# A change to a kernel

A Trainium2 kernel in Tile for eight cores. Each change is traced through the code before it is run; then its result is given, and at the end why.

## The inputs

From the reference program:

~~~python
D_MODEL = 1024
BATCH = 1
SEQ = 512
DEPTH = 1
ATTN_HEAD_DIM = 64
ATTN_Q_HEADS = 16
ATTN_KV_HEADS = 2
ATTN_GROUP = ATTN_Q_HEADS // ATTN_KV_HEADS
ATTN_WIDTH = ATTN_Q_HEADS * ATTN_HEAD_DIM
ATTN_KV_WIDTH = ATTN_KV_HEADS * ATTN_HEAD_DIM
WINDOW = 128
ATTN_BLOCK = 128
HGRN_EXPAND = 128
HGRN_HEADS = D_MODEL // HGRN_EXPAND
HGRN_K = HGRN_EXPAND
HGRN_V = D_MODEL // HGRN_HEADS
HGRN_KEY_WIDTH = HGRN_HEADS * HGRN_K
HGRN_WIDTH = HGRN_HEADS * HGRN_V
CHUNK = 64
FFN_HIDDEN = -(-(8 * D_MODEL) // (3 * 256)) * 256
EPS = 1e-6
NEG_INF = -1e30
IN_SPLITS = (ATTN_WIDTH, ATTN_KV_WIDTH, ATTN_KV_WIDTH,
             HGRN_KEY_WIDTH, HGRN_KEY_WIDTH, HGRN_WIDTH, HGRN_WIDTH,
             D_MODEL, D_MODEL)
IN_WIDTH = sum(IN_SPLITS)
kernel_name = "hybrid_swa_sink_hgrn2_gated_block"
_drawn_inputs = setup_float32
def setup_float32(seed: int = 0) -> dict:
    key = jax.random.key(0)
    ks = jax.random.split(key, 20)
    D, F = D_MODEL, FFN_HIDDEN
    nrm = lambda k, shape, fan_in: jax.random.normal(k, shape, jnp.float32) * fan_in ** -0.5
    gain = lambda k, shape: 1.0 + 0.05 * jax.random.normal(k, shape, jnp.float32)
    return {
        "x": jax.random.normal(ks[0], (BATCH, SEQ, D), jnp.float32),
        "norm_mix_g": gain(ks[1], (DEPTH, D)),
        "w_in": nrm(ks[2], (DEPTH, D, IN_WIDTH), D),
        "b_in": 0.01 * jax.random.normal(ks[3], (DEPTH, IN_WIDTH), jnp.float32),
        "attn_sinks": 0.5 * jax.random.normal(ks[4], (DEPTH, ATTN_Q_HEADS), jnp.float32),
        "hgrn_lb_logits": gain(ks[5], (DEPTH + 1, HGRN_KEY_WIDTH)),
        "hgrn_norm_g": gain(ks[6], (DEPTH, HGRN_WIDTH)),
        "w_branch_attn": nrm(ks[7], (DEPTH, ATTN_WIDTH, D), ATTN_WIDTH),
        "w_branch_hgrn": nrm(ks[8], (DEPTH, HGRN_WIDTH, D), HGRN_WIDTH),
        "w_out": nrm(ks[9], (DEPTH, D, D), D),
        "norm_ffn_g": gain(ks[10], (DEPTH, D)),
        "w_ffn_gate": nrm(ks[11], (DEPTH, D, F), D),
        "w_ffn_up": nrm(ks[12], (DEPTH, D, F), D),
        "w_ffn_down": nrm(ks[13], (DEPTH, F, D), F),
        "norm_final_g": gain(ks[14], (D,)),
    }
def setup_float32(seed=0):
    import zlib
    import numpy as np
    out = dict(_drawn_inputs(seed))
    spreads = {}
    factors = {'b_in': 5.456, 'attn_sinks': 8.0, 'hgrn_lb_logits': 8.0, 'hgrn_norm_g': 3.5}
    for name, (base, spread) in spreads.items():
        noise = np.random.default_rng([zlib.crc32(name.encode()), seed]).standard_normal(out[name].shape)
        drawn = base * np.exp(spread * noise) if base else spread * noise
        out[name] = __import__('jax').numpy.asarray(drawn.astype(out[name].dtype))
    for name, factor in factors.items():
        out[name] = (out[name] * factor).astype(out[name].dtype)
    return out
def setup_inputs():
    return {k: jnp.asarray(v).astype(jnp.bfloat16) for k, v in setup_float32(0).items()}
~~~

## The kernel

This version passes the check below.

~~~python
from concourse import mybir
import concourse.bass as bass
BF = mybir.dt.bfloat16
F32 = mybir.dt.float32
U8 = mybir.dt.uint8
ACTF = mybir.ActivationFunctionType
OP = mybir.AluOpType
AX = mybir.AxisListType
EPS = 1e-6
LNEXP = "natural_log_exp_and_others"
NEG = -1e30
def input_shard_spec():
    ax = ("core_a", "core_b", "hbm")
    return {
        "w_ffn_gate": (None, None, ax),
        "w_ffn_up": (None, None, ax),
        "w_ffn_down": (None, ax, None),
        "hgrn_lb_logits": (None, ax),
        "hgrn_norm_g": (None, ax),
        "attn_sinks": (None, ax),
        "norm_ffn_g": (None, ax),
    }
def kernel(tc, ins, outs):
    nc = tc.nc
    V, S, P, T = nc.vector, nc.scalar, nc.gpsimd, nc.tensor
    G = [list(range(8))]
    ET = mybir.EngineType
    with (
        tc.sbuf_pool(name="sb", bufs=1) as sb,
        tc.sbuf_pool(name="wk", bufs=2) as wk,
        tc.psum_pool(name="psA", bufs=6) as psA,
        tc.psum_pool(name="psB", bufs=2) as psB,
        tc.manual_schedule(engines={ET.Activation, ET.PE, ET.DVE, ET.Pool}),
    ):
        def mm_tile(name, shape=(128, 512)):
            return psA.tile(list(shape), F32, name=name, tag="mm")
        def tp_tile(name):
            return psB.tile([128, 1024], BF, name=name, tag="tp")
        pidg = nc.gpsimd.partition_id()
        xt = [sb.tile([128, 1152], BF, name=f"x{t}", tag=f"x{t}") for t in range(4)]
        xv = ins["x"][0].rearrange("(t p) d -> t p d", p=128)
        for t in range(4):
            nc.sync.dma_start(out=xt[t][:, 0:1024], in_=xv[t])
        pid = nc.sync.partition_id()
        bin_ = ins["b_in"]
        kvo = pidg // 4 * 64
        ident = sb.tile([128, 128], BF, name="ident")
        P.memset(ident[:], 0.0)
        P.affine_select(out=ident[:], in_=ident[:], compare_op=OP.not_equal, fill=1.0, base=0,
                        pattern=[[-1, 128]], channel_multiplier=1)
        rows1 = sb.tile([8, 128], BF, name="rows1")
        rows = sb.tile([11, 128], BF, name="rows")
        rowF = sb.tile([1, 128], BF, name="rowF")
        S.preload_act_table_set(LNEXP)
        S.dma_start(out=rows1[:], in_=ins["norm_mix_g"][0].rearrange("(k p) -> k p", p=128))
        S.dma_start(out=rows[9:11, :], in_=ins["hgrn_lb_logits"][:, :])
        S.dma_start(out=rows[8:9, :], in_=ins["hgrn_norm_g"][:, :])
        b6 = bin_[0, 1280:7424].rearrange("(j c) -> j c", c=1024)
        P.dma_start(out=rows[0:6, :], in_=b6[:, bass.ds(pidg * 128, 128)])
        P.dma_start(out=rows[6:7, :], in_=bin_[:, bass.ds(pidg * 128, 128)])
        P.dma_start(out=rows[7:8, :].rearrange("p (a c) -> p a c", a=2),
                    in_=bin_[:, bass.ds(kvo + 1024, 64)].unsqueeze(1).to_broadcast([1, 2, 64]))
        bv = sb.tile([128, 192], BF, name="bv")
        P.dma_start(out=bv[:, 0:128], in_=bin_[:, bass.ds(pidg * 128 + 3328, 128)].to_broadcast([128, 128]))
        P.dma_start(out=bv[:, 128:192], in_=bin_[:, bass.ds(kvo + 1152, 64)].to_broadcast([128, 64]))
        sinks = sb.tile([128, 2], BF, name="sinks")
        wi = ins["w_in"][0].rearrange("(k p) e -> p k e", p=128)
        def wslice(name, off):
            t = sb.tile([128, 8, 128], BF, name=name, tag=name)
            nc.sync.dma_start(out=t[:], in_=wi[:, :, bass.ds(pid * 128 + off, 128)])
            return t
        def colslice(name, src):
            t = sb.tile([128, 8, 128], BF, name=name)
            nc.sync.dma_start(out=t[:], in_=ins[src][0].rearrange("(k p) e -> p k e", p=128)[:, :, bass.ds(pid * 128, 128)])
            return t
        w_hf = wslice("w_hf", 2304)
        w_hq = wslice("w_hq", 1280)
        w_v = wslice("w_v", 3328)
        w_aq = wslice("w_aq", 0)
        w_kv = sb.tile([128, 8, 2, 128], BF, name="w_kv", tag="w_kv")
        nc.sync.dma_start(out=w_kv[:], in_=wi[:, :, 1024:1280].rearrange("p k (a c) -> p k a c", a=2))
        nc.sync.dma_start(out=sinks[:], in_=ins["attn_sinks"][:, :].to_broadcast([128, 2]))
        nc.sync.dma_start(out=rowF[:], in_=ins["norm_ffn_g"][:, :])
        w_hg = wslice("w_hg", 4352)
        w_gb = wslice("w_gb", 6400)
        w_ga = wslice("w_ga", 5376)
        w_bh = colslice("w_bh", "w_branch_hgrn")
        w_ba = colslice("w_ba", "w_branch_attn")
        xc = sb.tile([128, 4, 128], BF, name="xc")
        nc.sync.dma_start(out=xc[:], in_=ins["x"][0].rearrange("(t p) d -> p t d", p=128)[:, :, bass.ds(pid * 128, 128)])
        w_o = colslice("w_o", "w_out")
        w_g = sb.tile([128, 8, 352], BF, name="w_g")
        w_u = sb.tile([128, 8, 352], BF, name="w_u")
        w_d = sb.tile([128, 3, 1024], BF, name="w_d")
        gfin = sb.tile([64, 256], BF, name="gfin")
        nc.sync.dma_start(out=w_g[:], in_=ins["w_ffn_gate"][0].rearrange("(k p) e -> p k e", p=128))
        nc.sync.dma_start(out=w_u[:], in_=ins["w_ffn_up"][0].rearrange("(k p) e -> p k e", p=128))
        nc.sync.dma_start(out=w_d[:, 0:2, :], in_=ins["w_ffn_down"][0][0:256, :].rearrange("(m p) d -> p m d", p=128))
        nc.sync.dma_start(out=w_d[0:96, 2, :], in_=ins["w_ffn_down"][0][256:352, :])
        nc.sync.dma_start(out=gfin[:], in_=ins["norm_final_g"][:].rearrange("(j f) -> j f", j=4)
                          .unsqueeze(0).to_broadcast([16, 4, 256]))
        warm = sb.tile([128, 512], BF, name="warm")
        V.memset(warm[:], 0.0)
        eps = sb.tile([128, 1], F32, name="eps")
        V.memset(eps[:], EPS)
        wps = mm_tile("wps")
        for i in range(5):
            T.matmul(wps[:], lhsT=warm[:, 0:128], rhs=warm[:], start=True, stop=True)
        kz = sb.tile([128, 2, 512], BF, name="kz", tag="kz")
        V.memset(kz[:], 0.0)
        va = sb.tile([128, 4, 2, 128], BF, name="va", tag="va")
        V.memset(va[:], 0.0)
        ones_m = sb.tile([128, 128], BF, name="ones_m")
        V.memset(ones_m[:], 1.0)
        oneD = sb.tile([128, 128], BF, name="oneD")
        V.memset(oneD[:], 1.0 / 128)
        kvg = pidg // 4 * 64
        rmask = sb.tile([128, 8, 64], F32, name="rmask")
        P.memset(rmask[:], 1.0)
        P.memset(rmask[:, :, 0:1], 0.0)
        v2 = sb.tile([128, 4, 2, 128], BF, name="v2")
        P.memset(v2[:], 0.0)
        aT = sb.tile([128, 4, 128], BF, name="aT")
        P.memset(aT[:], 0.0)
        bvh = sb.tile([128, 64], BF, name="bvh")
        cm = sb.tile([128, 128], BF, name="cm")
        P.memset(cm[:], 1.0)
        P.affine_select(out=cm[:], in_=cm[:], compare_op=OP.is_ge, fill=0.0, base=0,
                        pattern=[[1, 128]], channel_multiplier=-1)
        P.memset(cm[0:64, 64:128], 0.0)
        cmu = sb.tile([128, 4, 128], U8, name="cmu")
        P.tensor_copy(cmu[:], cm[:].unsqueeze(1).to_broadcast([128, 4, 128]))
        g1 = sb.tile([128, 8], F32, name="g1")
        uT = sb.tile([128, 8, 512], BF, name="uT")
        ssq = sb.tile([128, 4], F32, name="ssq")
        rst = sb.tile([128, 4], F32, name="rst")
        dg = sb.tile([128, 4, 128], BF, name="dg")
        rb = sb.tile([128, 512], F32, name="rb")
        rbb = sb.tile([128, 512], BF, name="rbb")
        vec1_ps = mm_tile("vec_ps")
        T.matmul(vec1_ps[:, 0:8], lhsT=rows1[:], rhs=ident[0:8, 0:8], start=True, stop=True)
        tpx = [(psB if q < 2 else psA).tile([128, 2, 512], BF, name="tpx", tag="tp" if q < 2 else "mm")
               for q in range(4)]
        def sq(eng, t):
            j = wk.tile([128, 1024], BF, name="j")
            if eng is S:
                S.activation(j[:], xt[t][:, 0:1024], ACTF.Square, accum_out=ssq[:, t:t + 1])
            else:
                V.scalar_tensor_tensor(j[:], xt[t][:, 0:1024], 1.0, xt[t][:, 0:1024], OP.mult, OP.mult,
                                       accum_out=ssq[:, t:t + 1])
        def xT(t):
            for k in KORD:
                T.transpose(tpx[k // 2][:, k % 2, 128 * t:128 * t + 128], xt[t][:, 128 * k:128 * k + 128], ident[:])
        def evac(k, eng):
            if eng is S:
                S.activation(uT[:, k, :], tpx[k // 2][:, k % 2, :], ACTF.Copy, scale=g1[:, k:k + 1])
            else:
                V.tensor_scalar(uT[:, k, :], tpx[k // 2][:, k % 2, :], g1[:, k:k + 1], None, OP.mult)
        KORD = (2, 3, 0, 1, 6, 7, 4, 5)
        KHF = (2, 3, 0, 1, 6, 4, 7, 5)
        sq(S, 0)
        V.tensor_copy(g1[:], vec1_ps[:, 0:8])
        sq(V, 1)
        sq(S, 2)
        sq(V, 3)
        for t in range(4):
            xT(t)
        vec_ps = mm_tile("vec_ps")
        T.matmul(vec_ps[:, 0:11], lhsT=rows[:], rhs=ident[0:11, 0:11], start=True, stop=True)
        evac(2, S)
        evac(3, S)
        evac(0, V)
        evac(1, V)
        S.activation(rst[:], ssq[:], ACTF.Ln, bias=eps[:], scale=1.0 / 1024)
        S.activation(rst[:], rst[:], ACTF.Exp, scale=-0.5)
        vec = sb.tile([128, 11], F32, name="vec")
        V.tensor_copy(vec[:], vec_ps[:, 0:11])
        dd = sb.tile([128, 2], F32, name="dd")
        V.tensor_tensor(dd[:, 0:1], vec[:, 9:10], vec[:, 10:11], OP.subtract)
        V.tensor_tensor(dd[:, 1:2], vec[:, 10:11], vec[:, 9:10], OP.subtract)
        for t in (0, 1):
            V.tensor_scalar(dg[:, t, :], ident[:], rst[:, t:t + 1], None, OP.mult)
        for t in (2, 3):
            S.activation(dg[:, t, :], ident[:], ACTF.Copy, scale=rst[:, t:t + 1])
        evac(4, V)
        evac(6, S)
        evac(5, V)
        S.activation(dd[:], dd[:], ACTF.Exp, scale=-1.0)
        evac(7, S)
        S.activation(dd[:], dd[:], ACTF.Ln, bias=1.0)
        p_hf = mm_tile("p_hf")
        rb_ps = mm_tile("rb_ps")
        for i, k in enumerate(KHF):
            T.matmul(p_hf[:], lhsT=w_hf[:, k, :], rhs=uT[:, k, :], start=(i == 0), stop=(i == 7))
            if i == 4:
                for t in range(4):
                    T.matmul(rb_ps[:, 128 * t:128 * t + 128], lhsT=ones_m[:], rhs=dg[:, t, :], start=True, stop=True)
        S.activation(rb[:], rb_ps[:], ACTF.Copy)
        lbs = sb.tile([128, 2], F32, name="lbs")
        S.activation(lbs[:], dd[:], ACTF.Exp, scale=-1.0)
        S.activation(rbb[:], rb_ps[:], ACTF.Copy)
        lb, omlb = lbs[:, 0:1], lbs[:, 1:2]
        b_hq = vec[:, 0:1]
        b_aq, b_k = vec[:, 6:7], vec[:, 7:8]
        nvec = sb.tile([128, 6], F32, name="nvec")
        V.tensor_scalar(nvec[:], vec[:, 0:6], -1.0, None, OP.mult)
        hb = sb.tile([128, 6], F32, name="hb")
        V.tensor_scalar(hb[:], vec[:, 0:6], 0.5, None, OP.mult)
        ng2 = sb.tile([128, 1], F32, name="ng2")
        V.tensor_scalar(ng2[:], vec[:, 8:9], 0.5, None, OP.mult)
        def sigmoid(out, e, src, neg_bias):
            S.activation(e, src, ACTF.Exp, bias=neg_bias, scale=-1.0)
            S.activation(e, e, ACTF.Ln, bias=1.0)
            S.activation(out, e, ACTF.Exp, scale=-1.0)
        uNt = [sb.tile([128, 1152], BF, name=f"un{q}", tag=f"x{q}") for q in range(4)]
        uN = [uNt[k // 2][:, 512 * (k % 2):512 * (k % 2) + 512] for k in range(8)]
        nomlb = sb.tile([128, 1], F32, name="nomlb")
        t_hf = sb.tile([128, 512], F32, name="t_hf", tag="b")
        V.tensor_tensor(t_hf[:], p_hf[:], rb[:], OP.mult)
        P.tensor_tensor(uN[6], uT[:, 6, :], rbb[:], OP.mult)
        P.tensor_tensor(uN[7], uT[:, 7, :], rbb[:], OP.mult)
        p_hq = mm_tile("p_hq")
        for k in range(8):
            T.matmul(p_hq[:], lhsT=w_hq[:, k, :], rhs=uT[:, k, :], start=(k == 0), stop=(k == 7))
        sig = sb.tile([128, 512], F32, name="sig", tag="sig")
        sigmoid(sig[:], t_hf[:], t_hf[:], nvec[:, 1:2])
        V.tensor_scalar(nomlb[:], omlb, -1.0, None, OP.mult)
        for k in range(4):
            V.tensor_tensor(uN[k], uT[:, k, :], rbb[:], OP.mult)
        logf = sb.tile([128, 512], F32, name="logf", tag="logf")
        S.activation(logf[:], sig[:], ACTF.Ln, bias=lb, scale=omlb)
        kk_ = sb.tile([128, 512], BF, name="kk", tag="kk")
        P.tensor_scalar(kk_[:], sig[:], nomlb[:], omlb, OP.mult, OP.add)
        t_hq = sb.tile([128, 512], F32, name="t_hq", tag="d")
        V.tensor_tensor(t_hq[:], p_hq[:], rb[:], OP.mult)
        sq_ = sb.tile([128, 512], F32, name="sq", tag="sq")
        sigmoid(sq_[:], sq_[:], t_hq[:], nvec[:, 0:1])
        V.tensor_tensor(uN[4], uT[:, 4, :], rbb[:], OP.mult)
        V.tensor_tensor(uN[5], uT[:, 5, :], rbb[:], OP.mult)
        def proj(name, w, ks=range(8), ps=None):
            if ps is None:
                ps = mm_tile(name)
            for k in ks:
                T.matmul(ps[:], lhsT=w(k), rhs=uN[k], start=(k == 0), stop=(k == 7))
            return ps
        p_vh = mm_tile("p_vh")
        for t in range(4):
            for k in range(8):
                T.matmul(p_vh[:, 128 * t:128 * t + 128], lhsT=uT[:, k, 128 * t:128 * t + 128], rhs=w_v[:, k, :],
                         start=(k == 0), stop=(k == 7))
        vh = sb.tile([128, 4, 128], BF, name="vh")
        def vh_cp(t):
            V.scalar_tensor_tensor(vh[:, t, :], p_vh[:, 128 * t:128 * t + 128], rst[:, t:t + 1], bv[:, 0:128],
                                   OP.mult, OP.add)
        b = sb.tile([128, 512], F32, name="b", tag="b")
        V.tensor_tensor_scan(b[:], rmask[:].rearrange("p a c -> p (a c)"), logf[:], 0.0, OP.mult, OP.add)
        b3 = b[:].rearrange("p (c s) -> p c s", s=64)
        d = sb.tile([128, 8, 64], F32, name="dd_", tag="kz2")
        V.tensor_tensor(d[:], b3, b3[:, :, 31:32].to_broadcast([128, 8, 64]), OP.subtract)
        df = d[:].rearrange("p c s -> p (c s)")
        al = sb.tile([128, 7], F32, name="al")
        V.tensor_tensor(al[:].unsqueeze(2), d[:, 0:7, 63:64], b3[:, 1:8, 31:32], OP.add)
        E1 = sb.tile([128, 512], BF, name="E1", tag="E1")
        E2 = sb.tile([128, 512], BF, name="E2", tag="E2")
        S.activation(E2[:], df, ACTF.Exp, scale=-1.0)
        S.activation(E1[:], df, ACTF.Exp)
        S.activation(al[:], al[:], ACTF.Exp)
        vh_cp(0)
        vh_cp(1)
        kt = sb.tile([128, 512], BF, name="kt")
        qt = sb.tile([128, 512], BF, name="qt")
        V.tensor_tensor(kt[:], kk_[:], E2[:], OP.mult)
        vh_cp(2)
        vh_cp(3)
        w_k = sb.tile([128, 8, 2, 64], BF, name="w_k", tag="w_k")
        w_va = sb.tile([128, 8, 64], BF, name="w_va")
        P.tensor_copy(w_k[:, :, 0, :], w_kv[:, :, 0, bass.ds(kvg, 64)])
        P.tensor_copy(w_k[:, :, 1, :], w_kv[:, :, 0, bass.ds(kvg, 64)])
        P.tensor_copy(v2[0:64, :, 0, :], vh[0:64])
        P.tensor_copy(v2[64:128, :, 1, :], vh[64:128])
        P.tensor_copy(w_va[:], w_kv[:, :, 1, bass.ds(kvg, 64)])
        qs = sb.tile([128, 512], BF, name="qs", tag="qs")
        p_aq = proj("p_aq", lambda k: w_aq[:, k, :])
        wk_ = lambda k: w_k[:, k, :, :].rearrange("p a c -> p (a c)")
        p_k = proj("p_k", wk_, range(3))
        V.scalar_tensor_tensor(qs[:], t_hq[:], b_hq, sq_[:], OP.add, OP.mult)
        kTt = sb.tile([128, 4, 128], BF, name="kTt")
        tp = tp_tile("tpk")
        for p in range(4):
            T.transpose(tp[:, 128 * p:128 * p + 128], kt[:, 128 * p:128 * p + 128], ident[:])
        proj("p_k", wk_, range(3, 6), p_k)
        V.tensor_copy(kTt[:].rearrange("p a c -> p (a c)"), tp[:, 0:512])
        V.tensor_tensor(qt[:], qs[:], E1[:], OP.mult)
        qa = sb.tile([128, 512], BF, name="qa")
        S.activation(qa[:], p_aq[:], ACTF.Identity, bias=b_aq)
        amask = sb.tile([128, 2, 256], BF, name="amask")
        P.memset(amask[:], 0.0)
        P.affine_select(out=amask[:], in_=amask[:], compare_op=OP.is_ge, fill=NEG, base=-1,
                        pattern=[[0, 2], [1, 256]], channel_multiplier=-1)
        P.affine_select(out=amask[:], in_=amask[:], compare_op=OP.is_ge, fill=NEG, base=128,
                        pattern=[[0, 2], [-1, 256]], channel_multiplier=1)
        amask0 = sb.tile([128, 2, 160], BF, name="amask0")
        P.memset(amask0[:], NEG)
        P.tensor_copy(amask0[:, :, 32:160], amask[:, :, 128:256])
        for am in (amask, amask0):
            P.tensor_scalar(am[:, :, 0], sinks[:], 8.0, None, OP.mult)
        oneH = sb.tile([128, 2, 128], BF, name="oneH")
        P.memset(oneH[:], 0.0)
        for hd in range(2):
            P.memset(oneH[:, hd, 64 * hd:64 * hd + 64], 1.0)
        pp = {n: sb.tile([128, 2, 256], BF, name=f"pp{n}") for n in range(4)}
        P.memset(pp[0][:, :, 0:96], 0.0)
        vp = sb.tile([128, 3, 2, 128], BF, name="vp")
        P.tensor_scalar(bvh[:], bv[:, 128:192], 0.5, None, OP.mult)
        selj = sb.tile([128, 4, 16, 4], BF, name="selj")
        sele = sb.tile([128, 2, 16, 4], BF, name="sele")
        bsum = sb.tile([64, 16, 4], F32, name="bsum")
        idf = sb.tile([128, 16], F32, name="idf")
        i4 = sb.tile([64, 16], F32, name="i4")
        sg = sb.tile([128, 512], BF, name="sg")
        gF = sb.tile([128, 1], F32, name="gF")
        ya_t = sb.tile([128, 512], BF, name="ya_t")
        yh = sb.tile([128, 512], BF, name="yh")
        t1 = sb.tile([128, 512], F32, name="t1", tag="sq")
        sga = sb.tile([128, 512], BF, name="sga")
        sgb = sb.tile([128, 512], BF, name="sgb")
        St = sb.tile([128, 7, 128], BF, name="St")
        Tc = sb.tile([128, 7, 128], F32, name="Tc")
        py, po, U, sc, pT, pvs = {}, {}, {}, {}, {}, {}
        def a_score(n):
            k0 = 32 if n == 0 else 1
            nk = 160 if n == 0 else 256
            pss = mm_tile("pss")
            s_ = pss[:, 0:2 * nk].rearrange("p (h k) -> p h k", h=2)
            am = amask0 if n == 0 else amask
            T.matmul(s_[:, :, 0:k0], lhsT=ident[:], rhs=am[:, :, 0:k0], start=True, stop=True)
            T.matmul(s_[:, :, k0:nk], lhsT=ident[:], rhs=am[:, :, k0:nk], start=True, stop=False)
            T.matmul(s_[:, :, k0:nk], lhsT=qa[:, 128 * n:128 * n + 128],
                     rhs=kz[:, :, 128 * (n + 1) - nk + k0:128 * (n + 1)], start=False, stop=True)
            sc[n] = s_
        def a_exp(n):
            nk = 160 if n == 0 else 256
            mx = wk.tile([128, 2], F32, name="mx", bufs=4)
            V.tensor_reduce(mx[:], sc[n], AX.X, OP.max)
            nm = wk.tile([128, 2], F32, name="nm", bufs=4)
            V.tensor_scalar(nm[:], mx[:], -0.125, None, OP.mult)
            for hd in range(2):
                S.activation(pp[n][:, hd, 256 - nk:256], sc[n][:, hd, :], ACTF.Exp, bias=nm[:, hd:hd + 1], scale=0.125)
        def a_tr(n, eng=None):
            tpp = tp_tile("tpp")
            for hd in range(2):
                for kb in range(2):
                    T.transpose(tpp[:, 256 * hd + 128 * kb:256 * hd + 128 * kb + 128],
                                pp[n][:, hd, 128 * kb:128 * kb + 128], ident[:])
            pT[n] = wk.tile([128, 2, 2, 128], BF, name="pT", bufs=4)
            pf = pT[n][:].rearrange("p a b c -> p (a b c)")
            if eng is None:
                V.tensor_copy(pf, tpp[:, 0:512])
            else:
                S.activation(pf, tpp[:, 0:512], ACTF.Copy)
        def a_pv(n):
            h, i0 = n // 2, 128 * (n % 2)
            if n % 2 == 0:
                py[h] = mm_tile("py")
            terms = [(va[:, n, hd, :], hd, 1) for hd in range(2)]
            if n > 0:
                terms += [(vp[:, n - 1, hd, :], hd, 0) for hd in range(2)]
            for i, (v_, hd, kb) in enumerate(terms):
                T.matmul(py[h][:, i0:i0 + 128], lhsT=v_, rhs=pT[n][:, hd, kb, :],
                         start=(i == 0), stop=(i == len(terms) - 1))
            for i in range(4):
                T.matmul(py[h][:, 256 + i0:256 + i0 + 128], lhsT=oneH[:, i // 2, :], rhs=pT[n][:, i // 2, i % 2, :],
                         start=(i == 0), stop=(i == 3))
        def a_norm(h):
            rl = wk.tile([128, 256], F32, name="rl")
            S.activation(rl[:], py[h][:, 256:512], ACTF.Ln)
            S.activation(rl[:], rl[:], ACTF.Exp, scale=-1.0)
            V.tensor_tensor(ya_t[:, 256 * h:256 * h + 256], py[h][:, 0:256], rl[:], OP.mult)
        def va_mm():
            pva = pvs[0] = mm_tile("p_va")
            for t in range(4):
                for k in range(8):
                    T.matmul(pva[:, 64 * t:64 * t + 64], lhsT=uN[k][:, 128 * t:128 * t + 128], rhs=w_va[:, k, :],
                             start=(k == 0), stop=(k == 7))
        def va_cp():
            V.scalar_tensor_tensor(va[:, :, 0, 0:64], pvs[0][:, 0:256].rearrange("p (t c) -> p t c", t=4), 0.5,
                                   bvh[:].unsqueeze(1).to_broadcast([128, 4, 64]), OP.mult, OP.add)
            P.tensor_copy(va[:, :, 1, 64:128], va[:, :, 0, 0:64])
            P.tensor_copy(vp[:], va[:, 0:3])
            P.memset(vp[0:1], 0.0)
        def u_mm(i):
            U[i] = mm_tile("U")
            for p in (2 * i, 2 * i + 1):
                T.matmul(U[i][:, 256 * (p % 2):256 * (p % 2) + 256], lhsT=kTt[:, p, :],
                         rhs=v2[:, p, :, :].rearrange("p a c -> p (a c)"), start=True, stop=True)
        def state(c):
            uc = U[c // 4][:, 128 * (c % 4):128 * (c % 4) + 128]
            if c == 0:
                V.tensor_copy(Tc[:, 0, :], uc)
            else:
                V.scalar_tensor_tensor(Tc[:, c, :], Tc[:, c - 1, :], al[:, c - 1:c], uc, OP.mult, OP.add)
        def state_s(c):
            S.activation(St[:, c, :], Tc[:, c, :], ACTF.Copy, scale=al[:, c:c + 1])
        osq, lr = {}, {}
        def h_out(h):
            po[h] = mm_tile("po")
            for p in (2 * h, 2 * h + 1):
                o0 = 128 * (p % 2)
                T.matmul(po[h][:, o0:o0 + 128], lhsT=vh[:, p, :], rhs=aT[:, p, :], start=True, stop=False)
                for e in range(2):
                    c = 2 * p + e
                    if c == 0:
                        continue
                    T.matmul(po[h][:, o0 + 64 * e:o0 + 64 * e + 64], lhsT=St[:, c - 1, :],
                             rhs=qt[:, 64 * c:64 * c + 64], start=False, stop=(e == 1))
            osq[h] = wk.tile([128, 256], BF, name="osq")
            S.activation(osq[h][:], po[h][:, 0:256], ACTF.Square)
        def h_norm(h):
            sl = slice(256 * h, 256 * h + 256)
            pm = mm_tile("pm")
            T.matmul(pm[:, 0:256], lhsT=oneD[:], rhs=osq[h][:], start=True, stop=True)
            lr = wk.tile([128, 256], F32, name="lr")
            S.activation(lr[:], pm[:, 0:256], ACTF.Ln, bias=eps[:])
            S.activation(lr[:], lr[:], ACTF.Exp, scale=-0.5)
            V.scalar_tensor_tensor(t1[:, sl], po[h][:, 0:256], ng2[:], lr[:], OP.mult, OP.mult)
            V.tensor_tensor(yh[:, sl], t1[:, sl], sg[:, sl], OP.mult)
        Ya = [sb.tile([128, 8, 256], BF, name=f"Ya{h}") for h in range(2)]
        Yh = [sb.tile([128, 8, 256], BF, name=f"Yh{h}") for h in range(2)]
        Mg = [sb.tile([128, 8, n], BF, name=f"Mg{h}") for h, n in enumerate((128, 128, 128, 128))]
        Hg = [sb.tile([128, 8, n], BF, name=f"Hg{h}") for h, n in enumerate((128, 128, 128, 128))]
        Sg = sb.tile([128, 512], BF, name="Sg")
        Rc = [sb.tile([128, 1152], BF, name=f"Rc{t}") for t in range(3)]
        Rc3 = [sb.tile([128, n], BF, name=f"Rc3{i}") for i, n in enumerate((640, 512))]
        Fo = [sb.tile([64, 8, 256], BF, name=f"Fo{t}") for t in range(4)]
        P.memset(Sg[:], 0.0)
        shared = [y[:] for y in (*Ya, *Yh, *Mg, *Hg, Sg, *Rc, *Rc3, *Fo)]
        with tc.collective(replica_groups=G, shared_outs=shared, sems=22) as cc:
            si = iter(cc.sems)
            def bcast(dst, src, sync=None, **kw):
                s = next(si)
                inc = cc.remote_dma_broadcast_einops(dst, src, remote_sem=s, **kw)
                cc.wait_inc(s, inc, acquire=[dst if sync is None else sync])
            AGP = "R p f -> S p R f"
            w_gb_ = lambda k: w_gb[:, k, :]
            w_ga_ = lambda k: w_ga[:, k, :]
            w_hg_ = lambda k: w_hg[:, k, :]
            ps_a = mm_tile("ps_a")
            for p in range(4):
                T.matmul(ps_a[:, 128 * p:128 * p + 128], lhsT=kt[:, 128 * p:128 * p + 128],
                         rhs=qt[:, 128 * p:128 * p + 128], start=True, stop=True)
            proj("p_k", wk_, range(6, 8), p_k)
            V.copy_predicated(aT[:].rearrange("p a c -> p (a c)"), cmu[:].rearrange("p a c -> p (a c)"), ps_a[:])
            u_mm(0)
            u_mm(1)
            S.activation(kz[0:64, 0, :], p_k[0:64, :], ACTF.Identity, bias=b_k[0:64, :])
            S.activation(kz[64:128, 1, :], p_k[64:128, :], ACTF.Identity, bias=b_k[64:128, :])
            for c in range(4):
                state(c)
                state_s(c)
            va_mm()
            va_cp()
            a_score(0)
            a_exp(0)
            p_hg = proj("p_hg", w_hg_, range(4))
            a_score(1)
            for c in range(4, 7):
                state(c)
                state_s(c)
            a_exp(1)
            proj("p_hg", w_hg_, range(4, 8), p_hg)
            h_out(0)
            a_score(2)
            a_exp(2)
            sgf = sb.tile([128, 512], F32, name="sgf", tag="b")
            sigmoid(sg[:], sgf[:], p_hg[:], nvec[:, 3:4])
            a_score(3)
            a_tr(0)
            h_out(1)
            a_tr(1)
            h_norm(0)
            bcast(Yh[0][:], yh[:, 0:256], repeat=AGP)
            a_exp(3)
            p_gb = proj("p_g", w_gb_, range(0, 2))
            a_pv(0)
            a_pv(1)
            a_tr(2, S)
            h_norm(1)
            bcast(Yh[1][:], yh[:, 256:512], repeat=AGP)
            proj("p_g", w_gb_, range(2, 4), p_gb)
            a_norm(0)
            bcast(Ya[0][:], ya_t[:, 0:256], repeat=AGP)
            a_tr(3)
            a_pv(2)
            proj("p_g", w_gb_, range(4, 6), p_gb)
            a_pv(3)
            a_norm(1)
            bcast(Ya[1][:], ya_t[:, 256:512], repeat=AGP)
            proj("p_g", w_gb_, range(6, 8), p_gb)
            gF_ps = tp_tile("gF_ps")[:, 0:2]
            T.transpose(gF_ps[:, 0:1], rowF[:], ident[0:1, 0:1])
            V.tensor_copy(gF[:], gF_ps[:, 0:1])
            V.tensor_reduce(idf[:], ident[:].rearrange("p (r a) -> p a r", a=16), AX.X, OP.add)
            V.tensor_reduce(i4[:], ident[0:64, 0:64].rearrange("p (a j) -> p a j", j=4), AX.X, OP.add)
            V.memset(selj[:], 0.0)
            for j in range(4):
                V.tensor_copy(selj[:, j, :, j:j + 1], idf[:].unsqueeze(2))
            V.tensor_copy(bsum[:], i4[:].unsqueeze(2).to_broadcast([64, 16, 4]))
            for o in range(2):
                V.tensor_copy(sele[:, o, :, :], ident[:].rearrange("p (j o a) -> p a j o", o=2, a=16)[:, :, :, o])
            S.preload_act_table_set("exp_and_others")
            S.activation(sgb[:], p_gb[:], ACTF.Tanh, bias=hb[:, 5:6], scale=0.5)
            p_ga = proj("p_g", w_ga_)
            S.activation(sga[:], p_ga[:], ACTF.Tanh, bias=hb[:, 4:5], scale=0.5)
            S.preload_act_table_set(LNEXP)
            mT = sb.tile([128, 512], BF, name="mT", tag="qs")
            PCS = ((0, 128), (128, 128), (256, 128), (384, 128))
            def keep_warm(n):
                ps = psB.tile([128, 512], F32, name="wps", tag="tp")
                for _ in range(n):
                    T.matmul(ps[:], lhsT=warm[:, 0:128], rhs=warm[:], start=True, stop=True)
            def branch(w, src, o, n):
                pb = mm_tile("pb")
                for r in range(8):
                    T.matmul(pb[:, 0:n], lhsT=w[:, r, :], rhs=src[:, r, o:o + n], start=(r == 0), stop=(r == 7))
                return pb
            def merge(i):
                lo, n = PCS[i]
                sl = slice(lo, lo + n)
                pa = branch(w_ba, Ya[lo // 256], lo % 256, n)
                t_a = wk.tile([128, 256], F32, name="t_a")
                V.scalar_tensor_tensor(t_a[:, 0:n], sga[:, sl], 1.0, pa[:, 0:n], OP.add, OP.mult)
                pb = branch(w_bh, Yh[lo // 256], lo % 256, n)
                t_b = wk.tile([128, 256], F32, name="t_b")
                V.scalar_tensor_tensor(t_b[:, 0:n], sgb[:, sl], 1.0, pb[:, 0:n], OP.add, OP.mult)
                V.tensor_tensor(mT[:, sl], t_a[:, 0:n], t_b[:, 0:n], OP.add)
                bcast(Mg[i][:], mT[:, sl], repeat=AGP)
            hT = sb.tile([128, 512], BF, name="hT", tag="E1")
            hgT = sb.tile([128, 512], BF, name="hgT", tag="E2")
            rh = sb.tile([128, 512], F32, name="rh", tag="sig")
            hsq = sb.tile([128, 512], BF, name="hsq", tag="kk")
            def h_mm(i):
                lo, n = PCS[i]
                sl = slice(lo, lo + n)
                ph = mm_tile("ph")
                for a in range(n // 128):
                    T.matmul(ph[:, 128 * a:128 * a + 128], lhsT=xc[:, lo // 128 + a, :], rhs=ident[:],
                             start=(a == 0), stop=False, skip_group_check=True)
                for r in range(8):
                    T.matmul(ph[:, 0:n], lhsT=w_o[:, r, :], rhs=Mg[i][:, r, :], start=False, stop=(r == 7),
                             skip_group_check=True)
                V.tensor_scalar(hgT[:, sl], ph[:, 0:n], gF[:], None, OP.mult)
                bcast(Hg[i][:], hgT[:, sl], repeat=AGP)
                S.activation(hsq[:, sl], ph[:, 0:n], ACTF.Square)
                S.activation(hT[:, sl], ph[:, 0:n], ACTF.Copy)
            def h_stat():
                pst = psB.tile([128, 512], F32, name="pst", tag="tp")
                T.matmul(pst[:], lhsT=ones_m[:], rhs=hsq[:], start=True, stop=True)
                srow = sb.tile([1, 512], BF, name="srow")
                V.tensor_copy(srow[:, 0:256], pst[0:1, 0:256])
                V.tensor_copy(srow[:, 256:512], pst[0:1, 256:512])
                bcast(Sg[0:8, :], srow[:], repeat="R p f -> S (R p) f", sync=Sg[:])
            zT = sb.tile([128, 3, 512], BF, name="zT", tag="w_kv")
            MS = (128, 128, 96)
            def ffn_mm(i, m):
                n = PCS[i][1]
                pgu = mm_tile("pgu")
                for e, w in enumerate((w_g, w_u)):
                    for r in range(8):
                        T.matmul(pgu[0:MS[m], n * e:n * e + n], lhsT=w[:, r, 128 * m:128 * m + MS[m]], rhs=Hg[i][:, r, :],
                                 start=(r == 0), stop=(r == 7))
                return pgu
            def rstd_h():
                pr_ = psB.tile([128, 512], F32, name="pr", tag="tp")
                T.matmul(pr_[:], lhsT=ones_m[:], rhs=Sg[:], start=True, stop=True)
                S.activation(rh[:], pr_[:], ACTF.Ln, bias=eps[:], scale=1.0 / 1024)
                S.activation(rh[:], rh[:], ACTF.Exp, scale=-0.5)
            ab_tags = iter(("d", "logf", "b", "kz", "va", "kz2") * 2)
            def ffn_scale(i, m, pgu):
                lo, n = PCS[i]
                pm_ = MS[m]
                tag = next(ab_tags)
                ab = sb.tile([128, 2, 256], F32, name="ab", tag=tag)
                V.tensor_tensor(ab[0:pm_, :, 0:n], pgu[0:pm_, 0:2 * n].rearrange("p (e c) -> p e c", e=2),
                                rh[0:pm_, lo:lo + n].unsqueeze(1).to_broadcast([pm_, 2, n]), OP.mult)
                return ab
            def ffn_act(i, m, ab):
                lo, n = PCS[i]
                pm_ = MS[m]
                s1_ = wk.tile([128, 256], BF, name="s1_", bufs=3)
                S.activation(s1_[0:pm_, 0:n], ab[0:pm_, 0, 0:n], ACTF.Silu)
                V.tensor_tensor(zT[0:pm_, m, lo:lo + n], s1_[0:pm_, 0:n], ab[0:pm_, 1, 0:n], OP.mult)
            pays = [sb.tile([128, 1152], BF, name="pay", tag=f"x{t}") for t in range(4)]
            def hxt(h):
                tph = tp_tile("tph")
                for i in range(2):
                    T.transpose(tph[:, 128 * i:128 * i + 128], hT[:, 256 * h + 128 * i:256 * h + 128 * i + 128], ident[:])
                for i in range(2):
                    V.tensor_copy(pays[2 * h + i][:, 0:128], tph[:, 128 * i:128 * i + 128])
            A2A = "R (S a) f -> S (R a) f"
            def down(t):
                pay = pays[t]
                blocks = ((0, 512), (512, 512)) if t < 3 else ((0, 512), (512, 256), (768, 256))
                for i, (c0, cn) in enumerate(blocks):
                    ps = mm_tile("pd")
                    for m in range(3):
                        T.matmul(ps[:, 0:cn], lhsT=zT[0:MS[m], m, 128 * t:128 * t + 128],
                                 rhs=w_d[0:MS[m], m, c0:c0 + cn], start=(m == 0), stop=(m == 2))
                    dst = pay[:, 128 + c0:128 + c0 + cn]
                    if i % 2 == 0:
                        S.activation(dst, ps[:, 0:cn], ACTF.Copy)
                    else:
                        V.tensor_copy(dst, ps[:, 0:cn])
                    if t == 3 and i == 0:
                        bcast(Rc3[0][:], pay[:, 0:640], rearrange=A2A)
                if t < 3:
                    bcast(Rc[t][:], pay[:], rearrange=A2A)
                else:
                    bcast(Rc3[1][:], pay[:, 640:1152], rearrange=A2A)
            outv = outs[0][0].rearrange("(t r a) (j f) -> t (a j) r f", t=4, r=8, j=4)
            accs, fss = {}, {}
            def f_acc(t, js=(0, 1, 2, 3)):
                if js[0] == 0:
                    accs[t] = mm_tile("acc")
                acc = accs[t]
                if js[0] == 0:
                    own = (Rc3[0] if t == 3 else Rc[t])[:, 0:128]
                    for o in range(2):
                        T.matmul(acc[0:64, 128 * o:128 * o + 128], lhsT=sele[:, o].rearrange("p a j -> p (a j)"),
                                 rhs=own, start=(o == 0), stop=False, skip_group_check=True)
                for j in js:
                    src = Rc[t][:, 128 + 256 * j:384 + 256 * j] if t < 3 else (
                        Rc3[0][:, 128 + 256 * j:384 + 256 * j] if j < 2 else Rc3[1][:, 256 * j - 512:256 * j - 256])
                    T.matmul(acc[0:64, 0:256], lhsT=selj[:, j].rearrange("p a j -> p (a j)"), rhs=src,
                             start=False, stop=(j == 3), skip_group_check=True)
            def f_sq(t):
                acc = accs[t]
                fj = wk.tile([64, 256], BF, name="fj")
                fs = fss[t] = wk.tile([64, 1], F32, name="fs", bufs=4)
                S.activation(fj[:], acc[0:64, 0:256], ACTF.Square, accum_out=fs[:])
            def f_out(t):
                acc, fs = accs[t], fss[t]
                ptot = psB.tile([128, 512], F32, name="ptot", tag="tp")
                T.matmul(ptot[0:64, 0:1], lhsT=bsum[:].rearrange("p a c -> p (a c)"), rhs=fs[:], start=True, stop=True)
                fr = wk.tile([64, 1], F32, name="fr")
                S.activation(fr[:], ptot[0:64, 0:1], ACTF.Ln, bias=eps[0:64, :], scale=1.0 / 1024)
                S.activation(fr[:], fr[:], ACTF.Exp, scale=-0.5)
                fo = wk.tile([64, 256], BF, name="fo", bufs=4)
                V.scalar_tensor_tensor(fo[:], acc[0:64, 0:256], fr[:], gfin[:], OP.mult, OP.mult)
                bcast(Fo[t][:], fo[:], repeat=AGP)
                nc.sync.dma_start(out=outv[t], in_=Fo[t][:])
            for i in range(4):
                merge(i)
            for i in range(4):
                h_mm(i)
            pgu, abt = {}, {}
            pgu[0, 0] = ffn_mm(0, 0)
            h_stat()
            pgu[0, 1] = ffn_mm(0, 1)
            pgu[0, 2] = ffn_mm(0, 2)
            rstd_h()
            for m in range(3):
                abt[0, m] = ffn_scale(0, m, pgu[0, m])
            for m in range(3):
                pgu[1, m] = ffn_mm(1, m)
                abt[1, m] = ffn_scale(1, m, pgu[1, m])
            S.preload_act_table(ACTF.Silu)
            hxt(0)
            hxt(1)
            def gu(i, m):
                pgu[i, m] = ffn_mm(i, m)
            def sc_(i, m):
                abt[i, m] = ffn_scale(i, m, pgu[i, m])
            def act(*ms):
                for i, m in ms:
                    ffn_act(i, m, abt[i, m])
            gu(2, 0)
            act((0, 0), (0, 1), (0, 2))
            sc_(2, 0)
            gu(2, 1)
            act((1, 0), (1, 1))
            sc_(2, 1)
            gu(2, 2)
            act((1, 2), (2, 0))
            sc_(2, 2)
            down(0)
            gu(3, 0)
            act((2, 1), (2, 2))
            sc_(3, 0)
            down(1)
            gu(3, 1)
            act((3, 0),)
            sc_(3, 1)
            down(2)
            act((3, 1),)
            f_acc(0)
            f_sq(0)
            gu(3, 2)
            sc_(3, 2)
            act((3, 2),)
            S.preload_act_table_set(LNEXP)
            f_out(0)
            down(3)
            f_acc(1)
            f_sq(1)
            f_out(1)
            f_acc(2)
            f_sq(2)
            f_out(2)
            f_acc(3, (0, 1))
            f_acc(3, (2, 3))
            f_sq(3)
            f_out(3)
~~~

## The check

Each version is built for the chip and then run in the instruction-level simulator with its race detector on. The run must end, and the outputs must be finite and agree with the reference within bounds. A version can fail by a data race, a semaphore race, a deadlock, NaN or inf, wrong values, a read of memory that it has not written, or a refusal by the build. The simulator fills memory that was never written with NaN and refuses most reads of bytes that still belong to an earlier tile. Tile gives a tile its slot at its first write; tiles of one tag take their slots in the order in which the code first writes them, while other ready work may be reordered; a deadlock over slots is found when the kernel is built.

## Change 1, to the kernel above

~~~diff
--- before.py
+++ after.py
@@ -118,11 +118,8 @@
         rmask = sb.tile([128, 8, 64], F32, name="rmask")
         P.memset(rmask[:], 1.0)
         P.memset(rmask[:, :, 0:1], 0.0)
-        v2 = sb.tile([128, 4, 2, 128], BF, name="v2")
-        P.memset(v2[:], 0.0)
         aT = sb.tile([128, 4, 128], BF, name="aT")
         P.memset(aT[:], 0.0)
-        bvh = sb.tile([128, 64], BF, name="bvh")
         cm = sb.tile([128, 128], BF, name="cm")
         P.memset(cm[:], 1.0)
         P.affine_select(out=cm[:], in_=cm[:], compare_op=OP.is_ge, fill=0.0, base=0,
@@ -157,7 +154,7 @@
             else:
                 V.tensor_scalar(uT[:, k, :], tpx[k // 2][:, k % 2, :], g1[:, k:k + 1], None, OP.mult)
         KORD = (2, 3, 0, 1, 6, 7, 4, 5)
-        KHF = (2, 3, 0, 1, 6, 4, 7, 5)
+        KHF = (2, 3, 0, 1, 6, 4, 5, 7)
         sq(S, 0)
         V.tensor_copy(g1[:], vec1_ps[:, 0:8])
         sq(V, 1)
@@ -178,10 +175,25 @@
         dd = sb.tile([128, 2], F32, name="dd")
         V.tensor_tensor(dd[:, 0:1], vec[:, 9:10], vec[:, 10:11], OP.subtract)
         V.tensor_tensor(dd[:, 1:2], vec[:, 10:11], vec[:, 9:10], OP.subtract)
-        for t in (0, 1):
-            V.tensor_scalar(dg[:, t, :], ident[:], rst[:, t:t + 1], None, OP.mult)
-        for t in (2, 3):
-            S.activation(dg[:, t, :], ident[:], ACTF.Copy, scale=rst[:, t:t + 1])
+        for t in range(4):
+            P.tensor_scalar(dg[:, t, :], ident[:], rst[:, t:t + 1], None, OP.mult)
+        amask = sb.tile([128, 2, 256], BF, name="amask")
+        P.memset(amask[:], 0.0)
+        P.affine_select(out=amask[:], in_=amask[:], compare_op=OP.is_ge, fill=NEG, base=-1,
+                        pattern=[[0, 2], [1, 256]], channel_multiplier=-1)
+        P.affine_select(out=amask[:], in_=amask[:], compare_op=OP.is_ge, fill=NEG, base=128,
+                        pattern=[[0, 2], [-1, 256]], channel_multiplier=1)
+        amask0 = sb.tile([128, 2, 160], BF, name="amask0")
+        P.memset(amask0[:], NEG)
+        P.tensor_copy(amask0[:, :, 32:160], amask[:, :, 128:256])
+        oneH = sb.tile([128, 2, 128], BF, name="oneH")
+        P.memset(oneH[:], 0.0)
+        for hd in range(2):
+            P.memset(oneH[:, hd, 64 * hd:64 * hd + 64], 1.0)
+        pp = {n: sb.tile([128, 2, 256], BF, name=f"pp{n}") for n in range(4)}
+        P.memset(pp[0][:, :, 0:96], 0.0)
+        bvh = sb.tile([128, 64], BF, name="bvh")
+        P.tensor_scalar(bvh[:], bv[:, 128:192], 0.5, None, OP.mult)
         evac(4, V)
         evac(6, S)
         evac(5, V)
@@ -192,7 +204,7 @@
         rb_ps = mm_tile("rb_ps")
         for i, k in enumerate(KHF):
             T.matmul(p_hf[:], lhsT=w_hf[:, k, :], rhs=uT[:, k, :], start=(i == 0), stop=(i == 7))
-            if i == 4:
+            if i == 5:
                 for t in range(4):
                     T.matmul(rb_ps[:, 128 * t:128 * t + 128], lhsT=ones_m[:], rhs=dg[:, t, :], start=True, stop=True)
         S.activation(rb[:], rb_ps[:], ACTF.Copy)
@@ -270,48 +282,29 @@
         kt = sb.tile([128, 512], BF, name="kt")
         qt = sb.tile([128, 512], BF, name="qt")
         V.tensor_tensor(kt[:], kk_[:], E2[:], OP.mult)
-        vh_cp(2)
-        vh_cp(3)
         w_k = sb.tile([128, 8, 2, 64], BF, name="w_k", tag="w_k")
         w_va = sb.tile([128, 8, 64], BF, name="w_va")
         P.tensor_copy(w_k[:, :, 0, :], w_kv[:, :, 0, bass.ds(kvg, 64)])
         P.tensor_copy(w_k[:, :, 1, :], w_kv[:, :, 0, bass.ds(kvg, 64)])
-        P.tensor_copy(v2[0:64, :, 0, :], vh[0:64])
-        P.tensor_copy(v2[64:128, :, 1, :], vh[64:128])
         P.tensor_copy(w_va[:], w_kv[:, :, 1, bass.ds(kvg, 64)])
+        for am in (amask, amask0):
+            P.tensor_scalar(am[:, :, 0], sinks[:], 8.0, None, OP.mult)
         qs = sb.tile([128, 512], BF, name="qs", tag="qs")
         p_aq = proj("p_aq", lambda k: w_aq[:, k, :])
         wk_ = lambda k: w_k[:, k, :, :].rearrange("p a c -> p (a c)")
-        p_k = proj("p_k", wk_, range(3))
-        V.scalar_tensor_tensor(qs[:], t_hq[:], b_hq, sq_[:], OP.add, OP.mult)
+        p_k = proj("p_k", wk_, range(2))
         kTt = sb.tile([128, 4, 128], BF, name="kTt")
         tp = tp_tile("tpk")
         for p in range(4):
             T.transpose(tp[:, 128 * p:128 * p + 128], kt[:, 128 * p:128 * p + 128], ident[:])
-        proj("p_k", wk_, range(3, 6), p_k)
+        vh_cp(2)
         V.tensor_copy(kTt[:].rearrange("p a c -> p (a c)"), tp[:, 0:512])
+        vh_cp(3)
+        V.scalar_tensor_tensor(qs[:], t_hq[:], b_hq, sq_[:], OP.add, OP.mult)
         V.tensor_tensor(qt[:], qs[:], E1[:], OP.mult)
         qa = sb.tile([128, 512], BF, name="qa")
         S.activation(qa[:], p_aq[:], ACTF.Identity, bias=b_aq)
-        amask = sb.tile([128, 2, 256], BF, name="amask")
-        P.memset(amask[:], 0.0)
-        P.affine_select(out=amask[:], in_=amask[:], compare_op=OP.is_ge, fill=NEG, base=-1,
-                        pattern=[[0, 2], [1, 256]], channel_multiplier=-1)
-        P.affine_select(out=amask[:], in_=amask[:], compare_op=OP.is_ge, fill=NEG, base=128,
-                        pattern=[[0, 2], [-1, 256]], channel_multiplier=1)
-        amask0 = sb.tile([128, 2, 160], BF, name="amask0")
-        P.memset(amask0[:], NEG)
-        P.tensor_copy(amask0[:, :, 32:160], amask[:, :, 128:256])
-        for am in (amask, amask0):
-            P.tensor_scalar(am[:, :, 0], sinks[:], 8.0, None, OP.mult)
-        oneH = sb.tile([128, 2, 128], BF, name="oneH")
-        P.memset(oneH[:], 0.0)
-        for hd in range(2):
-            P.memset(oneH[:, hd, 64 * hd:64 * hd + 64], 1.0)
-        pp = {n: sb.tile([128, 2, 256], BF, name=f"pp{n}") for n in range(4)}
-        P.memset(pp[0][:, :, 0:96], 0.0)
         vp = sb.tile([128, 3, 2, 128], BF, name="vp")
-        P.tensor_scalar(bvh[:], bv[:, 128:192], 0.5, None, OP.mult)
         selj = sb.tile([128, 4, 16, 4], BF, name="selj")
         sele = sb.tile([128, 2, 16, 4], BF, name="sele")
         bsum = sb.tile([64, 16, 4], F32, name="bsum")
@@ -391,8 +384,10 @@
         def u_mm(i):
             U[i] = mm_tile("U")
             for p in (2 * i, 2 * i + 1):
-                T.matmul(U[i][:, 256 * (p % 2):256 * (p % 2) + 256], lhsT=kTt[:, p, :],
-                         rhs=v2[:, p, :, :].rearrange("p a c -> p (a c)"), start=True, stop=True)
+                for e in range(2):
+                    c0 = 256 * (p % 2) + 128 * e
+                    T.matmul(U[i][:, c0:c0 + 128], lhsT=kTt[64 * e:64 * e + 64, p, :],
+                             rhs=vh[64 * e:64 * e + 64, p, :], start=True, stop=True)
         def state(c):
             uc = U[c // 4][:, 128 * (c % 4):128 * (c % 4) + 128]
             if c == 0:
@@ -415,14 +410,15 @@
                              rhs=qt[:, 64 * c:64 * c + 64], start=False, stop=(e == 1))
             osq[h] = wk.tile([128, 256], BF, name="osq")
             S.activation(osq[h][:], po[h][:, 0:256], ACTF.Square)
+        def h_stat1(h):
+            pm = mm_tile("pm")
+            T.matmul(pm[:, 0:256], lhsT=oneD[:], rhs=osq[h][:], start=True, stop=True)
+            lr[h] = wk.tile([128, 256], F32, name="lr")
+            S.activation(lr[h][:], pm[:, 0:256], ACTF.Ln, bias=eps[:])
+            S.activation(lr[h][:], lr[h][:], ACTF.Exp, scale=-0.5)
         def h_norm(h):
             sl = slice(256 * h, 256 * h + 256)
-            pm = mm_tile("pm")
-            T.matmul(pm[:, 0:256], lhsT=oneD[:], rhs=osq[h][:], start=True, stop=True)
-            lr = wk.tile([128, 256], F32, name="lr")
-            S.activation(lr[:], pm[:, 0:256], ACTF.Ln, bias=eps[:])
-            S.activation(lr[:], lr[:], ACTF.Exp, scale=-0.5)
-            V.scalar_tensor_tensor(t1[:, sl], po[h][:, 0:256], ng2[:], lr[:], OP.mult, OP.mult)
+            V.scalar_tensor_tensor(t1[:, sl], po[h][:, 0:256], ng2[:], lr[h][:], OP.mult, OP.mult)
             V.tensor_tensor(yh[:, sl], t1[:, sl], sg[:, sl], OP.mult)
         Ya = [sb.tile([128, 8, 256], BF, name=f"Ya{h}") for h in range(2)]
         Yh = [sb.tile([128, 8, 256], BF, name=f"Yh{h}") for h in range(2)]
@@ -444,44 +440,51 @@
             w_gb_ = lambda k: w_gb[:, k, :]
             w_ga_ = lambda k: w_ga[:, k, :]
             w_hg_ = lambda k: w_hg[:, k, :]
+            proj("p_k", wk_, range(2, 4), p_k)
+            u_mm(0)
+            proj("p_k", wk_, range(4, 6), p_k)
+            u_mm(1)
+            proj("p_k", wk_, range(6, 8), p_k)
+            for c in range(3):
+                state(c)
+                state_s(c)
+            S.activation(kz[0:64, 0, :], p_k[0:64, :], ACTF.Identity, bias=b_k[0:64, :])
+            S.activation(kz[64:128, 1, :], p_k[64:128, :], ACTF.Identity, bias=b_k[64:128, :])
+            for c in range(3, 7):
+                state(c)
             ps_a = mm_tile("ps_a")
             for p in range(4):
                 T.matmul(ps_a[:, 128 * p:128 * p + 128], lhsT=kt[:, 128 * p:128 * p + 128],
                          rhs=qt[:, 128 * p:128 * p + 128], start=True, stop=True)
-            proj("p_k", wk_, range(6, 8), p_k)
             V.copy_predicated(aT[:].rearrange("p a c -> p (a c)"), cmu[:].rearrange("p a c -> p (a c)"), ps_a[:])
-            u_mm(0)
-            u_mm(1)
-            S.activation(kz[0:64, 0, :], p_k[0:64, :], ACTF.Identity, bias=b_k[0:64, :])
-            S.activation(kz[64:128, 1, :], p_k[64:128, :], ACTF.Identity, bias=b_k[64:128, :])
-            for c in range(4):
-                state(c)
-                state_s(c)
             va_mm()
-            va_cp()
             a_score(0)
             a_exp(0)
+            a_score(1)
             p_hg = proj("p_hg", w_hg_, range(4))
-            a_score(1)
-            for c in range(4, 7):
-                state(c)
+            for c in range(3, 7):
                 state_s(c)
+            va_cp()
             a_exp(1)
-            proj("p_hg", w_hg_, range(4, 8), p_hg)
             h_out(0)
             a_score(2)
+            proj("p_hg", w_hg_, range(4, 8), p_hg)
+            sgf = sb.tile([128, 512], F32, name="sgf", tag="b")
             a_exp(2)
-            sgf = sb.tile([128, 512], F32, name="sgf", tag="b")
-            sigmoid(sg[:], sgf[:], p_hg[:], nvec[:, 3:4])
             a_score(3)
+            h_out(1)
+            S.activation(sgf[:], p_hg[:], ACTF.Exp, bias=nvec[:, 3:4], scale=-1.0)
             a_tr(0)
-            h_out(1)
+            h_stat1(0)
+            a_exp(3)
+            S.activation(sgf[:], sgf[:], ACTF.Ln, bias=1.0)
+            S.activation(sg[:], sgf[:], ACTF.Exp, scale=-1.0)
             a_tr(1)
+            h_stat1(1)
             h_norm(0)
             bcast(Yh[0][:], yh[:, 0:256], repeat=AGP)
-            a_exp(3)
+            a_pv(0)
             p_gb = proj("p_g", w_gb_, range(0, 2))
-            a_pv(0)
             a_pv(1)
             a_tr(2, S)
             h_norm(1)
~~~

### Trace

1. The diff, hunk by hunk.
 - `v2` and its memset go; `bvh` is declared later.
 - `KHF` ends `4, 5, 7`; the `rb_ps` matmuls move from `i == 4` to `i == 5`.
 - `dg` is now written by four Pool `tensor_scalar`; `amask`, `amask0`, `oneH`, `pp`, `bvh` move up on Pool.
 - `vh_cp(2)`, `vh_cp(3)`, `qs` move on DVE; the two `v2` copies go; sink columns are written after the `w_va` copy; `p_k` is split 2/2/2/2.
 - `u_mm` becomes two matmuls per `p` over 64 partitions each, with `vh` as rhs, into the same `U[i]` tile (tag "mm").
 - `h_norm` is split: `h_stat1` fills `lr[h]`.
 - The collective block reorders `u_mm`, `state`, `ps_a`, scores, `h_out`, `sg` and `a_exp(3)`.

2. `KHF`. Does the accumulation still start and stop once? Trip 0 is k=2 with start, trip 4 is k=6, trip 5 is k=4, trip 7 is k=7 with stop. All of 0..7 appear once. The `rb_ps` matmuls go to another tile between trips, so p_hf's bank is not cleared. Evacuations of 4, 5 (DVE) and 6, 7 (ACT) do not depend on `p_hf`, so no cycle arises.

3. `P.tensor_scalar(dg[:, t, :], ident[:], rst[:, t:t + 1], ...)`. Operands are in SBUF; `rst` is written by the ACT `Exp` before it and is an F32 [128,1] pointer. GpSimd is barred from PSUM, and none is touched. `ones_m` and `dg` feed the PE afterwards. Closed.

4. Moved masks. Who writes column 0 before `a_score`? `amask0` is filled with NEG, columns 32:160 copied from `amask` 128:256, then `am[:, :, 0]` is written from `sinks` after the `w_va` copy. The copy takes no column 0 of `amask`, so its order with the sink write does not matter. `bvh` reads `bv[:, 128:192]`, loaded by a Pool DMA, and is first read in `va_cp`. `pp[0][:, :, 0:96]` is zeroed and `a_exp(0)` writes 96:256. Every byte has a writer.

5. DVE order around `kTt`. `vh_cp(2)` waits only for `p_vh`, complete before `p_aq` on PE; the kTt copy waits for the four transposes, which wait for `kt`, written earlier. `vh_cp(3)` precedes `u_mm(1)`'s use through a data dependency and needs no later PE work. `qs` and `qt` follow, before `ps_a`. No loop.

6. "mm" slots, six. At `U[0]`: p_vh, p_aq, p_k live, then U0, U1, ps_a make six. p_va needs a return: p_vh is freed by `vh_cp(3)`, p_aq by the ACT `qa`, neither waiting for p_va. Later p_k goes with the kz writes, U0/U1 with the `state` calls, ps_a with `copy_predicated`. Middle: at `po[1]` the live ones are p_hg, po0, pss2, pss3, po1; `a_exp(2)` frees pss2. pm0 is next, then ACT's `sgf` Exp frees p_hg and Ln frees pm0. `a_exp(3)` frees pss3 ahead of py and p_g. The slot deadlock question closes.

7. State order. `state(0..2)` use U0, c=3 uses U0 again, c=4..6 use U1; `Tc` c-1 is written before c. `state_s(3..6)` precede `h_out(1)`, which reads St[3..6]; `h_out(0)` reads St[0..2]. `lr[h]` is written in `h_stat1(h)` before `h_norm(h)`, with two `lr` and two `osq` buffers for two halves. `sg` is written before `h_norm(0)`. `sgf` under tag "b" follows the last readers of `b` (`d`, `al`). Closed.

8. `u_mm` arithmetic. For i=0, p=0: e=0 reads partitions 0..63 of `kTt[:, 0, :]` and `vh`, writes columns 0:128; e=1 reads partitions 64..127, writes 128:256. p=1 writes 256:384 and 384:512. For i=1, p=3, e=1 the last range is 384:512. The removed form had `v2` zero in the other half, so values agree. Each `start=True` clears the bank's written-bits but no group accumulates, so data survive.

9. `u_mm` in the array. May two of these run together in one bank? The operands start at partitions 0 and 64 with K=64, so the array row tiles differ: e=0 takes rows 0..63, e=1 rows 64..127. `U[i]` is [128, 512] F32, exactly one 2 KiB bank, and each output covers all 128 partitions, hence the same four quadrants. The Trainium skill's PSUM page states that different row tiles may not access one bank at the same time, that software must synchronize them, and that two such writes of one tiling mode into one bank × quadrant raise a collision, with disjoint columns no defence.

10. Does a line order them? Sequence: (p=0,e=0), (p=0,e=1), (p=1,e=0), (p=1,e=1), all on PE, all ready once `kTt` and `vh` exist. No instruction separates e=0 and e=1. The skill's TensorE page says matmuls in distinct row groups run concurrently, starting about 4 ns apart, completing in program order; that order does not keep their streaming apart. Tile gives two PE instructions queue order only, which is enough except across row tiles. No semaphore is added between them, so 128-column writes overlap in one bank.

11. Comparison of neighbours. `down` mixes K=128 and K=96 in a bank, but all start at partition 0; 96 rows and 128 rows both occupy row group 0, so they conflict in the array rather than run beside each other. `vec` with K=11 and `ptot` with K=64 each sit alone in their tile. The removed `v2` form used K=128, a single row tile. The e=0/e=1 pair is thus the only place with disjoint row tiles into one bank.

12. Weighing. Slots, masks, state order and values all close. The remaining fault is the row-tile pair in `u_mm`, present on every run for both `U` tiles. A forecast of a PSUM bank conflict follows; the residual doubt is whether the simulator's detector models concurrency of row tiles, for if it does not, the values are right and the version passes.

Verdict before the run: it fails with a data race (chance of passing: 33 in 100).

### Result

The version failed with a data race.

~~~text
concourse.bass_interp.WorkerRaceCondition: Worker process crashed during simulation: 1 (exit code 1), 2 (exit code 1), 3 (exit code 1), 4 (exit code 1), 5 (exit code 1), 6 (exit code 1), 7 (exit code 1), 8 (exit code 1)
Worker 1 raised bass_rust.PsumBankConflict: PSUM bank conflict (core 0): PE WRITE(U_491) and the earlier PE WRITE(U_491) both use PSUM bank 0, partitions 0-31, and nothing orders them: the earlier instruction is PE instruction #216 and engine PE is only synchronized with PE instructions through #210. PSUM collision: two Tensor Engine matmuls from different row tiles (stationary operands at SBUF partitions 0 and 64, tiling mode 64x128) write the same PSUM bank quadrant (partitions 0-127 and 0-127) without ordering. The PE array runs different row tiles of one tiling mode concurrently; on trn2 t [cut]
Prior Instruction I-492 :  PE Matmult out=[dt.float32@U_491_set:[[512, 128], [1, 128]]] in=[dt.bfloat16@vh_398_set:[[512, 64], [1, 128]], dt.bfloat16@kTt_435_set:[[512, 64], [1, 128]]] start_tensor_calc=True stop_tensor_calc=True tile_size=(64, 128) tile_position=(0, 0) ldweights=False  layer=timed_kernel
Current Instruction I-493 :  PE Matmult out=[dt.float32@U_491_set+128:[[512, 128], [1, 128]]] in=[dt.bfloat16@vh_398_set+32768:[[512, 64], [1, 128]], dt.bfloat16@kTt_435_set+32768:[[512, 64], [1, 128]]] start_tensor_calc=True stop_tensor_calc=True tile_size=(64, 128) tile_position=(64, 0) ldweights=False  layer=timed_kernel
Prior Instruction Traceback:
File "kernel.py", line 444, in kernel
u_mm(0)
File "kernel.py", line 389, in u_mm
T.matmul(U[i][:, c0:c0 + 128], lhsT=kTt[64 * e:64 * e + 64, p, :],
~~~

## Trying a fix

Steps 9 and 10 found this. I-492 (row position 0) and I-493 (row position 64) are the `e=0` and `e=1` matmuls of `p=0`, writing U_491 in bank 0 unordered. A repair must give each row tile its own bank; only `u_mm` has this slip.

~~~diff
--- before.py
+++ after.py
@@ -383,12 +383,13 @@
             P.memset(vp[0:1], 0.0)
         def u_mm(i):
-            U[i] = mm_tile("U")
+            if i == 0:
+                for e in range(2):
+                    U[e] = mm_tile("U")
             for p in (2 * i, 2 * i + 1):
                 for e in range(2):
-                    c0 = 256 * (p % 2) + 128 * e
-                    T.matmul(U[i][:, c0:c0 + 128], lhsT=kTt[64 * e:64 * e + 64, p, :],
+                    T.matmul(U[e][:, 128 * p:128 * p + 128], lhsT=kTt[64 * e:64 * e + 64, p, :],
                              rhs=vh[64 * e:64 * e + 64, p, :], start=True, stop=True)
         def state(c):
-            uc = U[c // 4][:, 128 * (c % 4):128 * (c % 4) + 128]
+            uc = U[c % 2][:, 128 * (c // 2):128 * (c // 2) + 128]
             if c == 0:
                 V.tensor_copy(Tc[:, 0, :], uc)
~~~

Each `U[e]` receives only row tile `e`; four blocks of 128 fill its 512 columns. Chunk c = 2p+e is read from `U[c % 2]` at 128*(c // 2). Both tiles are now live from `u_mm(0)`: with p_vh, p_aq and p_k that is five slots, and `ps_a` makes six as before. All `state` reads follow both calls and free the tiles before `copy_predicated`. The main doubt is a second fault in the reordered block that the conflict hid. Chance of passing: 87 in 100.

The patched version passed the check.

The run confirms that with `U[e]` the bank conflict is gone, and that slots and values still hold; the patched version was not run on a chip. The patch cures the fault, since the two row tiles no longer share a bank. Own banks are not the only repair, as the text before the patch has it: a semaphore wait between the two row tiles would order them too, and so would a return to the full-K form. The patch gives up an overlap: `state(0)` to `state(3)` read tiles that `u_mm(1)` also writes, so under bank-level tracking they wait for it, where in change 1 they needed only `u_mm(0)`.

## Why change 1 failed

The Trainium skill's PSUM page decides the case: TensorE writes from different row tiles of one tiling mode into one bank × quadrant need ordering from software, and neither disjoint columns nor queue order supplies it. Before the change, the zero-padded `v2` kept K at 128: one row tile, so no pair could overlap.

The hazard is real on trn2, not only in the detector: the PSUM page reports error 1004 measured for such writes at 4 or more fp32 columns, and these have 128. This kernel itself was not run on a chip.

The trace in hindsight. Steps 9 and 10 decided it and hold. The arithmetic of step 8 is sound. The result settles the doubt in step 12: the detector does model concurrent row tiles. The clean closures of slots, masks and state order fit the pass of the patched version, in which no second fault showed.

To carry over. When a full-K matmul is split into partition halves, check that the halves, being different row tiles, do not write the same PSUM bank and quadrant with no wait between them; disjoint columns and queue order do not protect them.
